# A change to a kernel

A Trainium2 kernel in raw Bass. Each change is traced through the code before it is run; then its result is given, and at the end why.

## The inputs

From the reference program:

~~~python
D_MODEL = 1024
BATCH = 1
SEQ = 512
DEPTH = 2
HEAD_DIM = 64
SB_HEADS = 4
MLA_HEADS = 4
RWKV_HEADS = 8
SB_WIDTH = SB_HEADS * HEAD_DIM
MLA_WIDTH = MLA_HEADS * HEAD_DIM
RWKV_WIDTH = RWKV_HEADS * HEAD_DIM
MIX_WIDTH = SB_WIDTH + MLA_WIDTH + RWKV_WIDTH
MLA_Q_LORA = 192
MLA_KV_LORA = 128
MLA_NOPE_DIM = 64
MLA_ROPE_DIM = 32
MLA_V_DIM = HEAD_DIM
ROPE_THETA = 10000.0
RWKV_DECAY_LORA = 64
RWKV_AAA_LORA = 64
RWKV_GATE_LORA = 128
RWKV_GN_EPS = 64e-5
SB_COLS = 3 * SB_WIDTH
MLA_COLS = MLA_Q_LORA + MLA_KV_LORA + MLA_ROPE_DIM
RWKV_COLS = 3 * RWKV_WIDTH + RWKV_DECAY_LORA + RWKV_AAA_LORA + RWKV_GATE_LORA
IN_COLS = SB_COLS + MLA_COLS + RWKV_COLS
D_FF = 2816
CONV_WIDTH = 3
Q_BLOCK = 128
LN_EPS = 1e-5
RMS_EPS = 1e-6
DEEPNORM_ALPHA = (2 * DEPTH) ** 0.25
DEEPNORM_BETA = (8 * DEPTH) ** -0.25
N_MIXERS = 2
N_LAYERS_A = (DEPTH + N_MIXERS - 1) // N_MIXERS
N_LAYERS_B = DEPTH // N_MIXERS
LRU_WIDTH = D_MODEL
LRU_HEADS = 4
CONV_WIDTH_2 = 4
LRU_C = 8.0
def setup_inputs(seed=0):
    out = dict(first_inputs(seed))
    for name, value in second_inputs(seed + 1).items():
        if name != "x":
            out[name + "_2"] = value
    return out
def setup_inputs(seed=0):
    import zlib
    import numpy as np
    out = dict(_drawn_inputs(seed))
    spreads = {}
    factors = {'mla_q_norm': 8.0,
     'mla_kv_norm': 8.0,
     'rwkv_w2': 8.0,
     'rwkv_a0': 7.211,
     'rwkv_k_k': 5.611,
     'rwkv_k_a': 4.78,
     'rwkv_gn_g': 8.0,
     'rwkv_gn_b': 8.0,
     'ffn_conv_b': 8.0,
     'norm_mix_g_2': 3.414,
     'lru_b_y_2': 8.0,
     'lru_b_in_2': 5.911,
     'lru_conv_b_2': 5.516,
     'lru_b_a_2': 8.0,
     'lru_b_x_2': 8.0,
     'lru_b_out_2': 22.199,
     'norm_ffn_g_2': 3.641,
     'pool_scale_2': 4.137}
    for name, (base, spread) in spreads.items():
        noise = np.random.default_rng([zlib.crc32(name.encode()), seed]).standard_normal(out[name].shape)
        drawn = base * np.exp(spread * noise) if base else spread * noise
        out[name] = __import__('jax').numpy.asarray(drawn.astype(out[name].dtype))
    for name, factor in factors.items():
        out[name] = (out[name] * factor).astype(out[name].dtype)
    return out
~~~

## The kernel

This version passes the check below. Parts that the changes do not touch are left out, as marked.

~~~python
from contextlib import ExitStack, contextmanager
import numpy as np
import concourse.bass as bass
from concourse import mybir
F32 = mybir.dt.float32
F32R = mybir.dt.float32r
BF16 = mybir.dt.bfloat16
I32 = mybir.dt.int32
ALU = mybir.AluOpType
ACT = mybir.ActivationFunctionType
AX_X = mybir.AxisListType.X
P = 128
S = 512
D = 1024
KT = D // P
CHUNK = KT * P
BLOCKS = S // P
DEPTH = 2
HD = 64
# ... lines 20 to 31 left out
C_MLA, C_SB, C_WAG = 0, 3, 9
C_UP, C_LORA = 11, 14
# ... lines 34 to 36 left out
C_WO = 26
C_FFN = []
# ... lines 39 to 57 left out
    def chunk(self, s, i=0):
        return self.pair0 * 2 + s + i * 2
    def landed(self, s, i=0):
        return (self.pair0 + s // 2 + i + 1) * 16
    def use(self, s, i=0):
        return self.bank(s, s % 2) + i
    def bank(self, s, parity):
        return self.use0[parity] + uses_before(s, parity, self.special, self.both)
def place1(layer):
    return Place(layer * (LC // 2), [layer * USES1[0], layer * USES1[1]], SPECIAL1,
                 BOTH1)
# ... lines 69 to 77 left out
    at, out = 0, {}
# ... lines 79 to 81 left out
    return out, at
# ... lines 83 to 89 stand in the diff
    c = np.zeros((P, NVC), np.float32)
    i, j = np.arange(P)[:, None], np.arange(P)[None, :]
    same = (i // HD) == (j // HD)
    def put(name, a, n=0):
        c[:, VC[name] + n:VC[name] + n + a.shape[1]] = a
    put("ident", (i == j))
    put("alpha", np.float32(ALPHA) * (i == j))
    put("neg_sb", np.where(j >= i, NEG, 0.0))
# ... lines 98 to 103 stand in the diff
    put("tri_incl", r <= t)
    put("upper_half", r < 32)
    put("lower_half", r >= 32)
# ... lines 107 to 124 left out
POOL_LOW = (1, 3, 5)
# ... lines 126 to 133 stand in the diff
def sums_before(k):
    return 2 + sum(SUMS[:k])
def sq_sums_before(k):
    return sum(SQ_SUMS[:k])
# ... lines 138 to 140 left out
def lows_before(k, turned=False):
    shared = len(POOL_LOW) * min(k, 3)
    return highs_before(k, turned) - shared
# ... lines 144 to 147 left out
def deferred_before(k):
    return sum(1 for d in DEFERRED if d < k)
# ... lines 150 to 154 left out
    def __init__(self, eng, sem, apart=None):
        self.eng, self.sem, self.base, self.n, self.apart = eng, sem, 0, 0, apart
# ... lines 157 to 159 left out
        wait = self.apart or type(self.eng).wait_ge
# ... lines 161 to 169 left out
def build(nc, x_in, stream, mod_stream, vecs1, vecs2, consts, bands, c_rows, out):
    ctx = ExitStack()
    with ctx:
# ... lines 173 to 175 left out
        def at(name, shape, offset, dt=F32):
            size = 4 * int(np.prod(shape[1:]))
            assert offset + size <= limit, (name, offset, size, limit)
            return nc.alloc_sbuf_tensor_at(name, shape, dt, offset=offset)
# ... lines 180 to 190 left out
        raw = sb("raw", [P, 2, CHUNK])
        wh = sb("wh", [P, 2, KT, P], F32R)
        wl = sb("wl", [P, 2, KT, P], F32R)
# ... lines 194 to 200 left out
        small = sb("small", [P, 16, 8])
        stat = sb("stat", [P, 4, 8])
        cc = sb("cc", [P, 4, 8])
        vcol = sb("vcol", [P, KT, 4], F32R)
        front_at = top[0]
        top[0] += 16384
        krv_at = top[0]
# ... lines 208 to 210 left out
        norm_sum = at("norm_sum", [P, S], krv_at)
        norm_sq = at("norm_sq", [P, S], krv_at + 2048)
        sq = at("sq", [P, 2, S], krv_at + 4096)
        nt = at("nt", [P, 2, S], krv_at + 12288)
        mean_t = at("mean_t", [P, S], krv_at + 8192)
# ... lines 216 to 221 stand in the diff
        r0 = top[0]
# ... lines 223 to 261 left out
        bl = rg("bl", [P, 2, 4, S])
# ... lines 263 to 279 left out
        lkT = rg("lkT", [P, 4, S])
# ... lines 281 to 289 left out
        pb = at("pb", [P, 2, 8, HD], decay_at)
# ... lines 291 to 297 left out
        hf = rg("hf", [P, 2, S])
        ua = rg("ua", [P, S + 4])
        cv = rg("cv", [P, S])
        gel = rg("gel", [P, S])
# ... lines 302 to 322 left out
        dbank = [ctx.enter_context(nc.psum_tensor(f"dense{i}", [P, S], F32)) for i in range(2)]
        aux = [ctx.enter_context(nc.psum_tensor(f"aux{i}", [P, S], F32)) for i in range(6)]
        def sem(name):
            return ctx.enter_context(nc.semaphore(name))
        def const(name, rows=slice(0, P), n=None, off=0):
            n = n if n is not None else dict(CONSTS)[name]
            return cst[rows, VC[name] + off:VC[name] + off + n]
        def vec(name, t, rows=slice(0, P)):
            return pv[rows, bass.ds(V1[name] + t, 1)]
# ... lines 332 to 338 left out
        hi_done = sem("hi_done")
        lo_done = sem("lo_done")
        pe_chunk = sem("pe_chunk")
        pe_half, hi_half, lo_half = sem("pe_half"), sem("hi_half"), sem("lo_half")
        bank_free = [sem("bank0_read"), sem("bank1_read")]
# ... lines 344 to 348 left out
        sq_ready, sums_tile, sums_pe = sem("sq_ready"), sem("sums_tile"), sem("sums_pe")
# ... lines 350 to 355 stand in the diff
        vtok_pe, vtok_ready = sem("vtok_pe"), sem("vtok_ready")
# ... lines 357 to 373 left out
        rkk_ready, bonus_pe, hats_ready = sem("rkk_ready"), sem("bonus_pe"), sem("hats_ready")
# ... lines 375 to 382 stand in the diff
        uw_pe, u_read0, u_read1 = sem("uw_pe"), sem("uw_read0"), sem("uw_read1")
# ... lines 384 to 386 left out
        wo_pe, sq_added = sem("wo_pe"), sem("sq_added")
# ... lines 388 to 397 left out
            sem("th_ready"), sem("a2_ready"), sem("m2_ready"), sem("m_ready"), sem("h_ready"))
# ... lines 399 to 405 stand in the diff
        NU = len(UNITS)
# ... lines 407 to 426 left out
        EXP_AT = range(16, 20)
# ... lines 428 to 434 stand in the diff
            pl = place1(k // 2)
            if k % 2:
                return bank_free[m % 2], pl.use(C_FFN[2][1] + m % 2, m // 2) + 1
            return bank_free[m % 2], pl.bank(C_WO + 5 + m // 2, m % 2)
# ... lines 439 to 505 left out
        def _(pe):
            def split_product(o, w, w_rows, k_rhs, first, last):
                (slot, cols), (h, l) = w, k_rhs
                a = wh[w_rows, slot].rearrange("p k m -> p (k m)")[:, cols:cols + P]
                b = wl[w_rows, slot].rearrange("p k m -> p (k m)")[:, cols:cols + P]
                pe.matmul(o, a, h, start=first, stop=False)
                pe.matmul(o, a, l, start=False, stop=False)
                return pe.matmul(o, b, h, start=False, stop=last)
# ... lines 514 to 548 left out
            def shared_low(tile_at, pool_at):
                def wait(k):
                    if k in POOL_LOW:
                        pe.wait_ge(xl_pool, pool_at + POOL_LOW.index(k) + 1)
                    else:
                        before = sum(1 for t in POOL_LOW if t < k)
                        pe.wait_ge(xl_ready, tile_at + k - before + 1)
                return wait
            def paired(pl, s, q, tile, order, h=xh, l=xl):
# ... lines 558 to 571 left out
                for j in range(2):
                    pe.wait_ge(lo_half, 2 * q + j + 1)
                    pe.wait_ge(bank_free[j], pl.use(s + j, 1))
                    for k in range(KT):
                        if k == 4:
                            pe.wait_ge(lo_done, pl.chunk(s + j, 1) + 1)
                        m = triple(s + j, k, h, l)
                    m.then_inc(pe_chunk, 1)
            def arriving(pl, s, q, count, tile, order=range(KT), h=xh, l=xl):
                paired(pl, s, q, tile, order, h, l)
                with pe.Fori(2, count // 2) as i:
# ... lines 583 to 590 stand in the diff
                    pe.wait_ge(sums_tile, sums_before(k) + 8)
                pe.matmul(aux[4 if square else 5][:], const("ones"),
                          norm_sq[:] if square else norm_sum[:], start=True, stop=True)\
                    .then_inc(sums_pe if square else mean_pe, 1)
# ... lines 595 to 603 stand in the diff
                        if half == 0:
                            pe.wait_ge(lo_done, pl.chunk(s + j) + 1)
# ... lines 606 to 633 stand in the diff
                                          (xh[:, t, :], xl[:, t, :]), t == 0, t == KT - 1)
                        if t == 3:
                            m.then_inc(pe_half, 1)
                        if t == KT - 1:
# ... lines 638 to 644 stand in the diff
                        m = triple(s + 2 + j, t)
# ... lines 646 to 652 stand in the diff
# ... lines 653 to 935 left out
            def inverses(L, pl):
# ... lines 937 to 963 left out
# ... lines 964 to 970 stand in the diff
# ... lines 971 to 997 left out
            def scan_chunks(L, b):
# ... lines 999 to 1005 stand in the diff
# ... lines 1006 to 1029 left out
                for p in range(4):
                    for e in range(2):
                        for c in range(2):
                            r, u = HALVES[c], uw[HALVES[c], s, 2 * p + e, 0, :]
# ... lines 1034 to 1040 stand in the diff
                            r = HALVES[c]
                            o = dbank[c][HALVES[e], p * HD:(p + 1) * HD]
                            m = pe.matmul(o, hats[r, 4, p, span(b, e)], lkT[r, p, span(b, e)],
# ... lines 1044 to 1079 left out
            for L in range(DEPTH):
                pl = place1(L)
                behind = 0
                if L == 0:
                    paired(pl, C_MLA, L * 2, in_turn(xl_ready, 0), range(KT))
# ... lines 1085 to 1091 stand in the diff
                for s in range(C_SB + 1 + behind, C_WAG + 1):
# ... lines 1093 to 1211 left out
            def pool_mix(g):
                pe.wait_ge(z_out, 4 * g + 4)
                for e in range(2):
# ... lines 1215 to 1218 left out
                    for s in range(BLOCKS):
                        z = z_tok[:, g, s, e * P:(e + 1) * P]
                        n = P if s == BLOCKS - 1 else P + 16
                        t = pe.matmul(o[:, s * P:s * P + n], z, band[:, 2 * g + (s == 0), 0:n],
                                      start=s == 0, stop=s == BLOCKS - 1, skip_group_check=True)
                    t.then_inc(pool_pe, 1)
# ... lines 1225 to 1231 stand in the diff
            norm_sums(6)
            pool_tokens(1)
            for j in range(2):
                pe.wait_ge(bank_free[j], pl.use(C_F1 + j))
# ... lines 1236 to 1238 left out
            pe.wait_ge(z_out, 4)
# ... lines 1240 to 1260 left out
        def _(act):
# ... lines 1262 to 1282 left out
            def rest(pl, s):
                slot = s % 2
                act.wait_ge(pe_chunk, pl.chunk(s) + 1)
                act.activation(wh[:, slot, 4:8].rearrange("p k m -> p (k m)"),
                               raw[:, slot, 4 * P:8 * P], ACT.Copy).then_inc(hi_done, 1)
            def square(k, m):
# ... lines 1289 to 1295 stand in the diff
                    act.wait_ge(sums_tile, sums_before(k) + m - 1)
                act.activation(sq[:, m % 2, :], x[:, m, :], ACT.Square).then_inc(sq_ready, 1)
            def squares(pl, k, s, m, i):
                act.wait_ge(bank_free[s % 2], pl.use(s, i) + 1)
                square(k, m)
            def norm_stats(k):
                act.wait_ge(var_ready, k + 1)
# ... lines 1303 to 1317 stand in the diff
                act.activation(vcol[:, :, 1], b, ACT.Copy).then_inc(vec_hi, 1)
            def ahead_hi(k, m, gain):
# ... lines 1320 to 1328 stand in the diff
                for m in range(KT):
                    act.wait_ge(n_mul, 8 * k + m + 1)
                    if k in IN_PLACE:
                        act.wait_ge(tile_used, 8 * in_place_before(k) + m + 1)
                    act.activation(xh[:, m, :], x[:, m, :], ACT.Identity, bias=vec(b, m))\
                        .then_inc(xh_ready, 1)
# ... lines 1335 to 1341 stand in the diff
                act.wait_ge(xl_ready, lows_before(k, True) + n + 1)
                act.activation(x[:, m, :], x[:, m, :], ACT.Identity, bias=vec(b, m))\
# ... lines 1344 to 1375 left out
            def projections(L, pl):
                behind = 2 if L and 1 in DEFERRED else 0
                if behind:
# ... lines 1379 to 1384 left out
                    for j in range(2):
                        rest(pl, C_MLA + 2 + j)
# ... lines 1387 to 1393 stand in the diff
                        shift_tile(1, n, "ln2_b")
                    act.wait_ge(vecs_ready, L + 1)
                else:
                    act.wait_ge(vecs_ready, L + 1)
                    early(pl, C_MLA, L * 2)
                    for j in range(2):
                        rest(pl, C_MLA + j)
                        act.activation(cq[:, j, :], dbank[j][:], ACT.Copy).then_inc(bank_free[j], 1)
# ... lines 1402 to 1608 left out
            def scan_chunks(L):
                act.wait_ge(inv_turned, L * 2 + 1)
                halves = XT[:].rearrange("q p (n t) -> q (p n) t", t=HD)
                act.activation(halves[:, :, 0:32], xT32[:], ACT.Copy,
                               scale=const("upper_half")).then_inc(xt_ready, 1)
                act.activation(halves[:, :, 32:64], xT32[:], ACT.Copy,
# ... lines 1615 to 1621 stand in the diff
                                   aux[2 + b % 2][:, 0:256].rearrange("q (h t) -> q h t", h=8),
                                   ACT.Copy, scale=const("lower_half")).then_inc(p_read, 1)
# ... lines 1624 to 1673 left out
            for L in range(DEPTH):
# ... lines 1675 to 1699 left out
                    turned_tiles(k, "ln1_b", pl, up, q)
# ... lines 1701 to 1705 left out
                for g, tiles in enumerate(GROUPS1):
                    up, down = C_FFN[g]
                    for i in range(tiles):
# ... lines 1709 to 1716 left out
                        else:
                            done(pl, up, i)
                        act.wait_ge(gel_ready, t)
# ... lines 1720 to 1726 stand in the diff
                        else:
                            src = TURNED[0] if early_chunks else dbank[0]
# ... lines 1729 to 1744 left out
                            shift_tile(k, i - 3, "ln1_b")
# ... lines 1746 to 1765 left out
            def modulated(k, bias, behind=None):
# ... lines 1767 to 1771 left out
                for m in range(KT):
                    act.wait_ge(n_mul, n0 + m + 1)
                    if behind is not None:
                        act.wait_ge(tile_used, 8 * in_place_before(k) + m + 1)
# ... lines 1776 to 1782 stand in the diff
# ... lines 1783 to 1785 left out
                act.activation(ua[:, 3:S + 3], dbank[j][:], ACT.Identity,
                               bias=vec2("b_in", m)).then_inc(bank_free[j], 1)
# ... lines 1788 to 1889 left out
            def ffn2(c0, q, k, lay, hid0, last):
# ... lines 1891 to 1902 left out
                def group(pg, h0, first, stats, end):
                    def up(i, j, src=dbank):
                        t = h0 + i * 2 + j
                        act.wait_ge(hf_ready, t)
# ... lines 1907 to 1913 stand in the diff
# ... lines 1914 to 1956 left out
# ... lines 1957 to 1963 stand in the diff
# ... lines 1964 to 1971 left out
        def _(dve):
            chain = Chain(dve, dve_chain)
            tt, stt, ts = dve.tensor_tensor, dve.scalar_tensor_tensor, dve.tensor_scalar
            MUL, ADD, SUB = ALU.mult, ALU.add, ALU.subtract
# ... lines 1976 to 1993 left out
            def rest(pl, s):
                slot = s % 2
                dve.wait_ge(hi_done, pl.chunk(s, 1) + 1)
                tt(wl[:, slot, 4:8].rearrange("p k m -> p (k m)"), raw[:, slot, 4 * P:8 * P],
                   wh[:, slot, 4:8].rearrange("p k m -> p (k m)").bitcast(F32), SUB)\
                    .then_inc(lo_done, 1)
            def refill(pl, s, i=0, more=True):
                if more:
                    prepare(pl.chunk(s, i) + 2, s % 2)
            def low(dst, src, hi, ready):
                tt(dst, src, hi.bitcast(F32), SUB).then_inc(ready, 1)
            def norm_scale(k, eps):
                dve.wait_ge(sums_pe, k + 1)
# ... lines 2007 to 2010 left out
# ... lines 2011 to 2017 stand in the diff
                else:
                    dve.wait_ge(sums_pe, k + 1)
# ... lines 2020 to 2029 stand in the diff
                    .then_inc(xl_ready, 1)
            def vec_split(g, b, value):
# ... lines 2032 to 2034 left out
                tt(vcol[:, :, 3], b, vcol[:, :, 1].bitcast(F32), SUB).then_inc(vec_ready, 1)
            def ahead_lo(k, m, gain):
                h, l = (xh, xl) if k in IN_PLACE else (hidh, hidl)
                dve.wait_ge(xh_ready, highs_before(k) + m + 1)
                stt(l[:, m, :], x[:, m, :], gain, h[:, m, :].bitcast(F32), MUL, SUB)\
# ... lines 2040 to 2059 stand in the diff
                elif m >= 6:
                    early_half(q + 1, m - 6)
            def turned_tiles(k, g, b, pl, s, q):
                early_half(q, 0)
                for m in range(3):
# ... lines 2065 to 2077 stand in the diff
                        centre(k, m + lead)
                    if m + 1 < KT:
                        scale(m + 1)
                    if m not in POOL_LOW:
                        dve.wait_ge(xh_ready, highs_before(k, True) + m + 1)
                        stt(xl[:, m, :], x[:, m, :], vec(b, m), xh[:, m, :].bitcast(F32), ADD, SUB)\
                            .then_inc(xl_ready, 1)
                    between(pl, s, q, m)
            def centred_tiles(k, g, b, high):
                lead = 3
                for m in range(lead):
                    centre(k, m)
                variance_tile(k)
                dve.wait_ge(rstd_ready, norms_scaled(k) + 1)
                def scale(m):
                    dve.wait_ge(centred_x, 8 * k + m + 1)
                    if m >= 2:
                        dve.wait_ge(n_aff, 8 * k + m - 1)
                        if high:
                            dve.wait_ge(xl_ready, lows_before(k) + m - 1
                                        - sum(1 for t in POOL_LOW if t < m - 1))
                    normal(m, vec(g, m), True)
                scale(0)
                for m in range(KT):
                    if m + lead < KT:
                        centre(k, m + lead)
                    if m + 1 < KT:
                        scale(m + 1)
                    if high and m not in POOL_LOW:
                        dve.wait_ge(xh_ready, highs_before(k) + m + 1)
                        shifted_low(m, vec(b, m))
# ... lines 2109 to 2342 left out
            def inverses(L):
# ... lines 2344 to 2350 stand in the diff
                    prod = outer[:, 0:n * w].rearrange("q (t j) -> q t j", j=w)
                    chain(tt(prod, mrow[:, k + 1:32, k:k + 1].to_broadcast([P, n, w]),
# ... lines 2353 to 2356 left out
                dve.transpose(xT32[:].rearrange("q n t -> q t n"), inv[:]).then_inc(inv_turned, 1)
# ... lines 2358 to 2465 left out
            for L in range(DEPTH):
# ... lines 2467 to 2475 left out
                ahead = k in DEFERRED
# ... lines 2477 to 2488 stand in the diff
                            dve.wait_ge(wo_pe, L * 8 + 4 + a + 1)
                        else:
# ... lines 2491 to 2514 stand in the diff
                        m = g * MODS + off + 2 * i + j - mod_late(L)
# ... lines 2516 to 2524 left out
                    for i in range(tiles):
# ... lines 2526 to 2548 left out
                        dve.wait_ge(pe_chunk, pl.chunk(up + 1, i) + 1)
                        dve.wait_ge(hidl_ready, t)
# ... lines 2551 to 2557 stand in the diff
                            tt(hf[:, 0, :], gel[:], src[:], MUL).then_inc(bank_free[1], 1)
# ... lines 2559 to 2780 left out
        def _(pool):
            chain = Chain(pool, pool_chain, wait_apart)
            for n, s in enumerate((mod_done, mod_done, sums_tile, sums_tile)):
                pool.memset(small[:, 14, n:n + 1], 0.0).then_inc(s, 1)
            pool.wait_ge(in_landed, 48)
            def clear_sums(k, ready, value, centred=False):
# ... lines 2787 to 2793 stand in the diff
                chain(pool.memset(norm_sq[:], 0.0))
            def low_parts(k):
                for n, m in enumerate(POOL_LOW):
# ... lines 2797 to 2802 stand in the diff
                        pool.wait_ge(*x_added(k, m))
# ... lines 2804 to 2811 stand in the diff
                    pool.wait_ge(sq_ready, 8 * k + m + 1)
                    pool.tensor_tensor(norm_sq[:], norm_sq[:], sq[:, m % 2, :], ALU.add)\
                        .then_inc(sq_added if k < 4 else sums_tile, 1)
            for L in range(DEPTH):
# ... lines 2816 to 2863 left out
# ... lines 2864 to 2871 stand in the diff
                for b in range(BLOCKS):
                    pool.wait_ge(prep_read, L * 36 + 8 + 2 * b + 2)
# ... lines 2874 to 2884 stand in the diff
# ... lines 2885 to 2975 left out
    at = 0
# ... lines 2977 to 3024 left out
~~~

## The check

Each version is built for the chip and then run in the instruction-level simulator with its race detector on. The run must end, and the outputs must be finite and agree with the reference within bounds. A version can fail by a data race, a semaphore race, a deadlock, NaN or inf, wrong values, a read of memory that it has not written, or a refusal by the build. The simulator fills memory that was never written with NaN and refuses most reads of bytes that still belong to an earlier tile. The race detector takes semaphore waits and drains, with what follows from them, as order. Queue order serves between TensorE's matmuls and transposes, except in the row-tile case below; on another engine it does not order a compute instruction's write after an earlier compute instruction's read, whatever the distance. It also counts as data races, when nothing orders them, two engines on one PSUM bank and 32-partition quadrant, reads included; two matmuls from different row tiles of one tiling mode into one bank and quadrant; and two Pool instructions in which different Q7 cores both read or both write the same 16 partitions, the cores being counted from each operand's start partition. A wait on an engine's compute instruction covers its earlier compute instructions. Most reads of SBUF or PSUM bytes last written under another tensor's name are refused, padding included.

## Change 1, to the kernel above

~~~diff
--- before.py
+++ after.py
@@ -83,7 +83,7 @@
 V1, NV1 = columns(LAYER_VECS)
 V2, NV2 = columns(VECS2)
 CONSTS = [("ident", 128), ("alpha", 128), ("neg_sb", 128), ("neg_mla", 128), ("heads", 128), ("ones", 128),
-          ("eye2", 64), ("tri", 64), ("tri_incl", 64), ("upper_half", 1),
+          ("fold", 2), ("eye2", 64), ("tri", 64), ("tri_incl", 64), ("upper_half", 1),
           ("lower_half", 1), ("rope", S), ("chunk_mask", S)]
 VC, NVC = columns(CONSTS)
 def constants():
@@ -98,6 +98,7 @@
     put("neg_mla", np.where(j > i, NEG, 0.0))
     put("heads", same)
     put("ones", np.ones((P, P)))
+    put("fold", i % 2 == j[:, 0:2])
     r, t = i % HD, np.arange(HD)[None, :]
     put("eye2", r == t)
     put("tri", r < t)
@@ -126,8 +127,8 @@
 DEFERRED = (0, 1, 2, 5)
 IN_PLACE = (1, 5)
 WIDE = (0, 1, 2, 3, 5)
-SUMS = (8, 8, 8, 8, 7, 8, 7, 0, 7)
-SQ_SUMS = (7, 8, 7, 8)
+SUMS = (0, 8, 0, 8, 7, 8, 7, 7, 7)
+SQ_SUMS = (14, 8, 14, 8)
 STAGE_NORM = (None, 0, 1, 2, 4, None, 5, 7)
 def norms_scaled(k):
     return k - (k > 6)
@@ -216,6 +217,7 @@
         rstd_t = at("rstd_t", [P, S], krv_at + 10240)
         var_t = at("var_t", [P, S], krv_at + 16384)
         ahead_t = at("ahead_t", [P, 2, S], krv_at + 18432)
+        rows_t = at("rows_t", [P, 2 * P], krv_at + 22528)
         wag_at = top[0]
         wag = sb("wag", [P, 2, S])
         st = at("st", [P, 4, 4, HD], wag_at)
@@ -350,6 +352,7 @@
         var_ready, sd_ready, stat_ready, rstd_ready = (sem("var_ready"), sem("sd_ready"),
                                                        sem("stat_ready"), sem("rstd_ready"))
         tile_used, ahead_ready = sem("tile_used"), sem("ahead_ready")
+        rows_read, cols_pe = sem("rows_read"), sem("cols_pe")
         mean_ready, mean_pe, centred_x = sem("mean_ready"), sem("mean_pe"), sem("centred_x")
         n_mul, n_aff, xl_pool = sem("n_mul"), sem("n_aff"), sem("xl_pool")
         shift_a = sem("shift_a")
@@ -375,8 +378,9 @@
         zero_ready, prep_pe, prep_read = sem("zero_ready"), sem("prep_pe"), sem("prep_read")
         diag_upper = sem("diag_upper")
         diag_copied = sem("diag_copied")
-        lb_masked, n_masked, lk_masked = sem("lb_masked"), sem("n_masked"), sem("lk_masked")
-        eye_ready, pb_zero, inv_turned = sem("eye_ready"), sem("pb_zero"), sem("inv_turned")
+        lbk_masked, n_masked = sem("lbk_masked"), sem("n_masked")
+        cleared, inv_turned = sem("cleared"), sem("inv_turned")
+        rstd_copied = sem("rstd_copied")
         rsum_ready = sem("rsum_ready")
         xt_ready, p_pe, p_read, q_pe, q_added = (sem("xt_ready"), sem("p_pe"), sem("p_read"),
                                                  sem("q_pe"), sem("q_added"))
@@ -399,7 +403,7 @@
         gx_ready, y_add = sem("gx_ready"), sem("y_add")
         band_landed, vec_hi, vec_ready = sem("band_landed"), sem("vec_hi"), sem("vec_ready")
         zshift_pe, zshift_ready = sem("zshift_pe"), sem("zshift_ready")
-        z_pe, z_out, pool_pe, sq_pe = sem("z_pe"), sem("z_out"), sem("pool_pe"), sem("sq_pe")
+        z_pe, z_out, pool_pe = sem("z_pe"), sem("z_out"), sem("pool_pe")
         out_tile, out_done = sem("out_tile"), sem("out_done")
         UNITS = [(kind, pair, i, e) for kind in ("sb", "mla") for pair in range(2)
                  for i in range(BLOCKS) for e in range(2)]
@@ -428,7 +432,8 @@
         OUT_AT = {30: 2, 31: 0}
         OUT_ORDER = (2, 0, 1, 3)
         MODS = 24
-        AHEAD, TURNED, COLS = (aux[0], aux[1]), (aux[3], aux[4]), aux[2]
+        AHEAD, TURNED, COLS = (aux[0], aux[1]), (aux[3], dbank[1]), aux[2]
+        MEAN, RSTD = aux[5], aux[4]
         def mod_late(L):
             return 4 if 2 * L in DEFERRED else 0
         def x_added(k, m):
@@ -583,8 +588,8 @@
                     for j in range(2):
                         dense(pl, s + j, i, h, l)
             def spread(k, square):
-                if k in (0, 2) and square:
-                    pe.wait_ge(sq_added, sq_sums_before(k) + 7)
+                if k in (0, 2):
+                    pe.wait_ge(sq_added, sq_sums_before(k) + (14 if square else 12))
                 elif k < 4 and square:
                     pe.wait_ge(sq_added, sq_sums_before(k) + 8)
                 else:
@@ -595,9 +600,6 @@
             def ahead_pair(pl, s, n, k):
                 h, l = (xh, xl) if k in IN_PLACE else (hidh, hidl)
                 low0, used0 = lows_before(k), 8 * in_place_before(k)
-                mine = slice(0, 4) if k < 4 else slice(1, 4, 2)
-                ours = slice(0, 2) if k < 4 else mine
-                n_hi = 4 if k < 4 else 2
                 pe.wait_ge(vec_ready, vecs_split(k))
                 for half in range(2):
                     for j in range(2):
@@ -606,28 +608,46 @@
                         for t in range(4 * half, 4 * half + 4):
                             if j == 0:
                                 pe.wait_ge(xl_ready, low0 + t + 1)
-                            split_product(AHEAD[j][:], ((s + j) % 2, t * P), slice(0, P),
-                                          (h[:, t, :], l[:, t, :]), t == 0, t == KT - 1)
-                            m = pe.matmul(COLS[:, 8 * j:8 * j + n_hi], wh[:, (s + j) % 2, t, :],
-                                          vcol[:, t, mine], start=t == 0 and j == 0, stop=False,
-                                          skip_group_check=True)
+                            m = split_product(AHEAD[j][:], ((s + j) % 2, t * P), slice(0, P),
+                                              (h[:, t, :], l[:, t, :]), t == 0, t == KT - 1)
                             if j == 1 and k in IN_PLACE:
                                 m.then_inc(tile_used, 1)
-                            m = pe.matmul(COLS[:, 8 * j:8 * j + 2], wl[:, (s + j) % 2, t, :],
-                                          vcol[:, t, ours], start=False, stop=t == KT - 1,
-                                          skip_group_check=True)
-                        m.then_inc(pe_half if half == 0 else pe_chunk, 1)
+                        if j == 0:
+                            m.then_inc(pe_half if half == 0 else pe_chunk, 1)
                         if half == 0 and j == 0 and k < 4:
                             spread(k, False)
+                    m = vector_rows(k, half)
+                    m.then_inc(pe_half if half == 0 else pe_chunk, 1)
                     if half == 0:
                         spread(k, True)
-            def turned_pair(pl, s, n, tile):
+            def vector_rows(k, half):
+                mine = slice(0, 4) if k < 4 else slice(1, 4, 2)
+                n = 4 if k < 4 else 2
+                for t in range(4 * half, 4 * half + 4):
+                    pe.matmul(COLS[0:n, 0:2 * P], vcol[:, t, mine], wh[:, :, t, :],
+                              start=t == 0, stop=False)
+                    m = pe.matmul(COLS[0:2, 0:2 * P], vcol[:, t, mine][:, 0:2], wl[:, :, t, :],
+                                  start=False, stop=t == KT - 1)
+                return m
+            def vector_columns(k):
+                pe.wait_ge(rows_read, deferred_before(k) + 1)
+                n, ones = (4, const("fold", slice(0, 4))) if k < 4 else \
+                    (2, const("ones", slice(0, 2), 2))
+                for j in range(2):
+                    m = pe.matmul(COLS[:, 256 + 2 * j:258 + 2 * j], rows_t[0:n, P * j:P * j + P],
+                                  ones, start=j == 0, stop=True, skip_group_check=True)
+                m.then_inc(cols_pe, 1)
+            def turned_pair(pl, s, n, k, tile):
                 q = halves(n)
                 for t in range(KT):
                     tile(t)
+                    if t == 3:
+                        vector_columns(k)
                     for j in range(2):
                         if t == 0:
                             pe.wait_ge(lo_half, 2 * q + j + 1)
+                            if j == 1:
+                                pe.wait_ge(bank_free[1], pl.use(s + 1) - 1)
                         if t == 4:
                             pe.wait_ge(lo_done, pl.chunk(s + j) + 1)
                         m = split_product(TURNED[j][:], ((s + j) % 2, t * P), slice(0, P),
@@ -638,7 +658,7 @@
                             m.then_inc(pe_chunk, 1)
                 for j in range(2):
                     pe.wait_ge(lo_half, 2 * (q + 1) + j + 1)
-                    pe.wait_ge(bank_free[j], pl.use(s + j, 1) - 2)
+                    pe.wait_ge(bank_free[j], pl.use(s + j, 1) - 2 + 2 * j)
                     for t in range(KT):
                         if t == 4:
                             pe.wait_ge(lo_done, pl.chunk(s + j, 1) + 1)
@@ -646,7 +666,7 @@
                     m.then_inc(pe_chunk, 1)
             def deferred(pl, s, n, k, count, tile):
                 ahead_pair(pl, s, n, k)
-                turned_pair(pl, s + 2, n, tile)
+                turned_pair(pl, s + 2, n, k, tile)
                 with pe.Fori(3, count // 2) as i:
                     for j in range(2):
                         dense(pl, s + j, i, xh, xl)
@@ -964,7 +984,7 @@
                 for _ in range(3):
                     pe.matmul(aux[0][:], const("ident"), cst[:, 0:S], start=True, stop=True)
                 pe.wait_ge(inv_turned, L * 2 + 2)
-                pe.wait_ge(pb_zero, L + 1)
+                pe.wait_ge(cleared, 2 * L + 2)
                 product(0)
                 mix_begin(L, pl, 5, 0)
                 product(1)
@@ -999,7 +1019,7 @@
                 k, s = L * 4 + b, b % 2
                 pe.wait_ge(u_read0, k + 1)
                 pe.wait_ge(u_read1, k + 1)
-                pe.wait_ge(lb_masked, k + 1)
+                pe.wait_ge(lbk_masked, 2 * k + 1)
                 pe.wait_ge(gz_read, k * 4)
                 for p in range(4):
                     for e in range(2):
@@ -1034,7 +1054,7 @@
                             o = dbank[c][HALVES[e], p * HD:(p + 1) * HD]
                             pe.matmul(o, u, bl[r, 1, p, span(b, e)], start=p == 0, stop=False,
                                       skip_group_check=True)
-                pe.wait_ge(lk_masked, k + 1)
+                pe.wait_ge(lbk_masked, 2 * k + 2)
                 for p in range(4):
                     for e in range(2):
                         for c in range(2):
@@ -1085,7 +1105,7 @@
                 elif 1 in DEFERRED:
                     behind = 2
                     ahead_pair(pl, C_MLA, L * 2, 1)
-                    turned_pair(pl, C_MLA + 2, L * 2, shared_low(lows_before(1, True), 3))
+                    turned_pair(pl, C_MLA + 2, L * 2, 1, shared_low(lows_before(1, True), 3))
                 else:
                     paired(pl, C_MLA, L * 2, shared_low(lows_before(1), 3), range(KT))
                 latent_sums(L)
@@ -1225,7 +1245,7 @@
             def pool_sums(m):
                 pe.wait_ge(sq_ready, 8 * 7 + m + 1)
                 add(1, sq[:, m % 2, :], m == 0, m == KT - 1)\
-                    .then_inc(sums_pe if m == KT - 1 else sq_pe, 1)
+                    .then_inc(sums_pe if m == KT - 1 else sums_tile, 1)
             pool_tokens(0)
             pe.wait_ge(vec_ready, vecs_split(4))
             pool_shift(0)
@@ -1289,7 +1309,7 @@
                 if m < 2:
                     act.wait_ge(sums_pe, k)
                 elif k in (0, 2):
-                    act.wait_ge(sq_added, sq_sums_before(k) + max(1, m - 2))
+                    act.wait_ge(sq_added, sq_sums_before(k) + max(3, 2 * m - 3))
                 elif k in (1, 3):
                     act.wait_ge(sq_added, sq_sums_before(k) + m - 1)
                 else:
@@ -1303,15 +1323,22 @@
                 act.activation(stat[:, 2, 0:4], stat[:, 2, 0:4], ACT.Sqrt).then_inc(sd_ready, 1)
             def mean_stats(k):
                 act.wait_ge(mean_pe, k + 1)
-                act.activation(mean_t[:], aux[5][:], ACT.Copy, scale=1.0 / D)\
+                act.activation(var_t[:], MEAN[:], ACT.Square, scale=1.0 / D)\
                     .then_inc(mean_ready, 1)
-                act.activation(var_t[:], aux[5][:], ACT.Square, scale=1.0 / D)\
-                    .then_inc(mean_ready, 1)
+                if k in DEFERRED:
+                    act.activation(mean_t[:], MEAN[:], ACT.Copy, scale=1.0 / D)\
+                        .then_inc(mean_ready, 1)
             def root_stats(k):
                 act.wait_ge(var_ready, k + 1)
                 act.activation(var_t[:], var_t[:], ACT.Ln).then_inc(sd_ready, 1)
                 act.wait_ge(sd_ready, k + 1)
-                act.activation(rstd_t[:], var_t[:], ACT.Exp, scale=-0.5).then_inc(rstd_ready, 1)
+                act.activation(RSTD[:], var_t[:], ACT.Exp, scale=-0.5).then_inc(rstd_ready, 1)
+                if k == 5:
+                    act.activation(rstd_t[:], var_t[:], ACT.Exp, scale=-0.5)\
+                        .then_inc(rstd_copied, 1)
+            def rows_out(k):
+                n = 4 if k < 4 else 2
+                act.activation(rows_t[0:n, :], COLS[0:n, 0:2 * P], ACT.Copy).then_inc(rows_read, 1)
             def vec_split(g, b):
                 if g is not None:
                     act.activation(vcol[:, :, 0], g, ACT.Copy, scale=-1.0)
@@ -1320,9 +1347,11 @@
                 dst = xh if k in IN_PLACE else hidh
                 act.activation(dst[:, m, :], x[:, m, :], ACT.Copy, scale=gain)\
                     .then_inc(xh_ready, 1)
-            def between(pl, s, q, m):
+            def between(pl, s, q, m, k):
                 if m in (0, 2):
                     rest(pl, s + m // 2)
+                    if m:
+                        rows_out(k)
                 elif m >= 6:
                     early_half(pl, s + 2, q + 1, m - 6)
             def turned_tiles(k, b, pl, s, q):
@@ -1335,7 +1364,7 @@
                     if m in POOL_LOW:
                         act.activation(x[:, m, :], x[:, m, :], ACT.Identity, bias=vec(b, m))\
                             .then_inc(n_aff, 1)
-                    between(pl, s, q, m)
+                    between(pl, s, q, m, k)
             OWN_LOW = tuple(m for m in range(KT) if m not in POOL_LOW)
             def shift_tile(k, n, b):
                 m = OWN_LOW[n]
@@ -1387,7 +1416,7 @@
                     for j in range(2):
                         act.wait_ge(ahead_ready, 2 * deferred_before(1) + j + 1)
                         act.activation(cq[:, j, :], ahead_t[:, j, :], ACT.Identity,
-                                       bias=small[:, 12, 4 * j + 1:4 * j + 2])\
+                                       bias=small[:, 12, 2 * j + 1:2 * j + 2])\
                             .then_inc(bank_free[j], 1)
                     act.activation(ckv[:], TURNED[0][:], ACT.Copy).then_inc(bank_free[0], 1)
                     for n in range(len(OWN_LOW)):
@@ -1615,7 +1644,7 @@
                                scale=const("lower_half")).then_inc(xt_ready, 1)
                 for b in range(BLOCKS):
                     act.wait_ge(p_pe, L * 4 + b + 1)
-                    act.wait_ge(pb_zero, L + 1)
+                    act.wait_ge(cleared, 2 * L + 2)
                     if b >= 2:
                         act.wait_ge(q_pe, L * 4 + b - 1)
                     act.activation(pb[:, b % 2, :, 0:32],
@@ -1720,7 +1749,7 @@
                         if early_chunks and i == 0:
                             act.wait_ge(ahead_ready, 2 * deferred_before(k) + 1)
                             act.activation(cv[:], ahead_t[:, 0, :], ACT.Identity,
-                                           scale=vec("conv2", 0), bias=small[:, 12, 2:3])
+                                           scale=vec("conv2", 0), bias=small[:, 12, 4:5])
                             act.wait_ge(conv_done, t)
                             act.activation(ua[:, 2:S + 2], ahead_t[:, 0, :], ACT.Identity,
                                            bias=small[:, 12, 1:2]).then_inc(bank_free[0], 1)
@@ -1776,7 +1805,7 @@
                     act.activation(xh[:, m, :], nt[:, m % 2, :], ACT.Identity,
                                    bias=bias(m)).then_inc(xh_ready, 1)
                     if behind is not None:
-                        between(*behind, m)
+                        between(*behind, m, k)
             act.wait_ge(fold_ready, 1)
             modulated(4, lambda m: mod[:, 0, m:m + 1])
             def conv_input(i, j):
@@ -1907,7 +1936,7 @@
                         if src is ahead_t:
                             act.wait_ge(ahead_ready, 2 * deferred_before(k) + j + 1)
                             act.activation(gel[:], ahead_t[:, j, :], ACT.Relu,
-                                           bias=small[:, 12, 4 * j + 1:4 * j + 2])\
+                                           bias=small[:, 12, 2 * j + 1:2 * j + 2])\
                                 .then_inc(bank_free[j], 1)
                         else:
                             act.activation(gel[:], src[j][:], ACT.Relu)\
@@ -1957,7 +1986,7 @@
             def pool_square(m):
                 act.wait_ge(y_add, 8 + m + 1)
                 if m >= 2:
-                    act.wait_ge(sq_pe, m - 1)
+                    act.wait_ge(sums_tile, sums_before(7) + m - 1)
                 act.activation(sq[:, m % 2, :], x[:, m, :], ACT.Square).then_inc(sq_ready, 1)
             pool_shift(0)
             norm_stats(6)
@@ -2011,7 +2040,7 @@
                 dve.reciprocal(inv, inv).then_inc(stat_ready, 1)
             def variance_tile(k):
                 if k < 4:
-                    dve.wait_ge(mean_ready, 2 * k + 2)
+                    dve.wait_ge(mean_ready, 2 * k + 1)
                     dve.wait_ge(sums_pe, k + 1)
                     chain(stt(var_t[:], aux[4][:], 1.0 / D, var_t[:], MUL, SUB))
                     ts(var_t[:], var_t[:], 0.0, LN_EPS, ALU.max, ADD).then_inc(var_ready, 1)
@@ -2020,10 +2049,10 @@
                     ts(var_t[:], aux[4][:], 1.0 / D, RMS_EPS, MUL, ADD).then_inc(var_ready, 1)
             def centre(k, m):
                 if m == 0:
-                    dve.wait_ge(mean_ready, 2 * k + 1)
-                tt(x[:, m, :], x[:, m, :], mean_t[:], SUB).then_inc(centred_x, 1)
+                    dve.wait_ge(mean_pe, k + 1)
+                stt(x[:, m, :], MEAN[:], -1.0 / D, x[:, m, :], MUL, ADD).then_inc(centred_x, 1)
             def normal(m, gain, wide):
-                stt(nt[:, m % 2, :], x[:, m, :], gain, rstd_t[:] if wide else aux[4][:], MUL, MUL)\
+                stt(nt[:, m % 2, :], x[:, m, :], gain, aux[4][:], MUL, MUL)\
                     .then_inc(n_mul, 1)
             def shifted_low(m, shift):
                 stt(xl[:, m, :], nt[:, m % 2, :], shift, xh[:, m, :].bitcast(F32), ADD, SUB)\
@@ -2040,20 +2069,21 @@
                     .then_inc(xl_ready, 1)
             def ahead_out(k, pl, s, j, also=None):
                 dve.wait_ge(pe_chunk, pl.chunk(s + j) + 1)
-                v = small[:, 12, 4 * j:4 * j + 4]
+                if j == 0:
+                    dve.wait_ge(cols_pe, deferred_before(k) + 1)
+                    chain(dve.tensor_copy(small[:, 12, 0:4], COLS[:, 256:260]))
+                    if also is not None:
+                        tt(small[:, 12, 4:5], small[:, 12, 1:2], also, MUL)
                 if k < 4:
-                    for n in range(2):
-                        t = column(v, n, 8 * j + n, 8 * j + 2 + n)
-                    chain(t)
-                    if also is not None:
-                        tt(v[:, 2:3], v[:, 1:2], also, MUL)
-                    chain(stt(ahead_t[:, j, :], mean_t[:], v[:, 0:1], AHEAD[j][:], MUL, ADD))
-                    tt(ahead_t[:, j, :], ahead_t[:, j, :], rstd_t[:], MUL).then_inc(ahead_ready, 1)
+                    if j == 0:
+                        dve.wait_ge(mean_ready, 2 * k + 2)
+                    chain(stt(ahead_t[:, j, :], mean_t[:], small[:, 12, 2 * j:2 * j + 1],
+                              AHEAD[j][:], MUL, ADD))
+                    tt(ahead_t[:, j, :], ahead_t[:, j, :], RSTD[:], MUL).then_inc(ahead_ready, 1)
                 else:
-                    column(v, 1, 8 * j, 8 * j + 1)
+                    if j == 0:
+                        dve.wait_ge(rstd_copied, 1)
                     tt(ahead_t[:, j, :], AHEAD[j][:], rstd_t[:], MUL).then_inc(ahead_ready, 1)
-            def column(v, n, a, b):
-                return ts(v[:, n:n + 1], COLS[:, a:a + 1], COLS[:, b:b + 1], None, ADD)
             def between(pl, s, q, m):
                 if m in (1, 3):
                     rest(pl, s + m // 2)
@@ -2065,13 +2095,13 @@
                     centre(k, m)
                 variance_tile(k)
                 early_half(q, 1)
-                lead = 5
+                lead = 6
                 for m in range(3, lead):
                     centre(k, m)
                 dve.wait_ge(rstd_ready, norms_scaled(k) + 1)
                 def scale(m):
                     dve.wait_ge(centred_x, 8 * k + m + 1)
-                    stt(x[:, m, :], x[:, m, :], vec(g, m), rstd_t[:], MUL, MUL).then_inc(n_mul, 1)
+                    stt(x[:, m, :], x[:, m, :], vec(g, m), RSTD[:], MUL, MUL).then_inc(n_mul, 1)
                 scale(0)
                 for m in range(KT):
                     if m + lead < KT:
@@ -2344,7 +2374,7 @@
                 flat = "q a b -> q (a b)"
                 dve.wait_ge(diag_copied, L * 4 + 4)
                 chain(dve.transpose(mrow[:].rearrange(flat), diag[:].rearrange(flat)))
-                dve.wait_ge(eye_ready, L + 1)
+                dve.wait_ge(cleared, 2 * L + 1)
                 chain(dve.tensor_copy(inv[:, 1:32, 0:1], mrow[:, 1:32, 0:1]))
                 for k in range(1, 31):
                     n, w = 31 - k, k + 1
@@ -2477,12 +2507,17 @@
                 if ahead:
                     vec_split(pv[:, V1["ln1_g"]:V1["ln1_g"] + 8],
                               pv[:, V1["ln1_b"]:V1["ln1_b"] + 8], vecs_split(k))
+                def tile_sum(m):
+                    if m > 1:
+                        dve.wait_ge(sq_added, sq_sums_before(k) + max(1, 2 * m - 4))
+                    tt(norm_sum[:] if m == KT - 1 else aux[3][:], x[:, m, :],
+                       x[:, 0, :] if m == 1 else aux[3][:], ADD).then_inc(sq_added, 1)
                 def square_sum(m):
                     dve.wait_ge(sq_ready, 8 * k + m + 1)
                     if m > 1:
-                        dve.wait_ge(sq_added, sq_sums_before(k) + m - 1)
-                    tt(norm_sq[:], sq[:, 0, :] if m == 1 else norm_sq[:], sq[:, m % 2, :], ADD)\
-                        .then_inc(sq_added, 1)
+                        dve.wait_ge(sq_added, sq_sums_before(k) + 2 * m - 1)
+                    tt(norm_sq[:] if m == KT - 1 else aux[4][:], sq[:, m % 2, :],
+                       sq[:, 0, :] if m == 1 else aux[4][:], ADD).then_inc(sq_added, 1)
                 for a in range(4):
                     for e in range(2):
                         if e == 0:
@@ -2491,24 +2526,20 @@
                             dve.wait_ge(pe_chunk, pl.chunk(C_WO + 4 + a) + 1)
                         m = 2 * a + e
                         tt(x[:, m, :], x[:, m, :], dbank[e][:], ADD).then_inc(bank_free[e], 1)
-                        if e and (ahead or a < 3):
-                            refill(pl, C_WO + 4 + a)
+                        if m:
+                            tile_sum(m)
                         if m >= 2:
                             square_sum(m - 1)
-                        if ahead and m:
+                        if m:
                             ahead_lo(k, m - 1, vec("ln1_g", m - 1))
                 square_sum(KT - 1)
-                if ahead:
-                    up = C_FFN[0][0]
-                    ahead_lo(k, KT - 1, vec("ln1_g", KT - 1))
-                    turned_tiles(k, "ln1_g", "ln1_b", pl, up, q)
-                    ahead_out(k, pl, up, 0, vec("conv2", 0))
-                    for j in range(2):
-                        rest(pl, up + 2 + j)
-                    ahead_out(k, pl, up, 1)
-                else:
-                    refill(pl, C_WO + 7)
-                    centred_tiles(k, "ln1_g", "ln1_b", True)
+                up = C_FFN[0][0]
+                ahead_lo(k, KT - 1, vec("ln1_g", KT - 1))
+                turned_tiles(k, "ln1_g", "ln1_b", pl, up, q)
+                ahead_out(k, pl, up, 0, vec("conv2", 0))
+                for j in range(2):
+                    rest(pl, up + 2 + j)
+                ahead_out(k, pl, up, 1)
                 for g, tiles in enumerate(GROUPS1):
                     up, down = C_FFN[g]
                     def mod_product(off, i, j):
@@ -2551,7 +2582,7 @@
                         dve.wait_ge(gel_ready, t + 1)
                         if early_chunks and i == 0:
                             dve.wait_ge(ahead_ready, 2 * deferred_before(k) + 2)
-                            stt(hf[:, 0, :], ahead_t[:, 1, :], small[:, 12, 5:6], gel[:], ADD, MUL)\
+                            stt(hf[:, 0, :], ahead_t[:, 1, :], small[:, 12, 3:4], gel[:], ADD, MUL)\
                                 .then_inc(bank_free[1], 1)
                         else:
                             src = TURNED[1] if early_chunks else dbank[1]
@@ -2787,7 +2818,6 @@
                 pool.wait_ge(sums_pe, k)
                 wait_apart(pool, ready, value)
                 if k in (0, 2):
-                    chain(pool.memset(norm_sum[:], 0.0))
                     return
                 if centred:
                     pool.memset(norm_sum[:], 0.0)
@@ -2797,6 +2827,12 @@
                     pool.wait_ge(n_aff, 8 * k + (n if k in DEFERRED else m) + 1)
                     pool.tensor_tensor(xl[:, m, :], x[:, m, :], xh[:, m, :].bitcast(F32),
                                        ALU.subtract).then_inc(xl_pool, 1)
+            def low_weights(n, slot):
+                pool.wait_ge(hi_done, n + 1)
+                pool.wait_ge(lo_done, n)
+                pool.tensor_tensor(wl[:, slot].rearrange("p k m -> p (k m)"), raw[:, slot, :],
+                                   wh[:, slot].rearrange("p k m -> p (k m)").bitcast(F32),
+                                   ALU.subtract).then_inc(lo_done, 1)
             def sum_tiles(k):
                 for m in range(SUMS[k]):
                     if k < 4:
@@ -2804,8 +2840,6 @@
                         pool.wait_ge(sums_tile, sums_before(k) + m)
                         pool.tensor_tensor(norm_sum[:], norm_sum[:], x[:, m, :], ALU.add)\
                             .then_inc(sums_tile, 1)
-                        if k in (0, 2):
-                            continue
                         pool.wait_ge(sq_added, sq_sums_before(k) + m)
                     else:
                         pool.wait_ge(sums_tile, sums_before(k) + m)
@@ -2864,8 +2898,8 @@
                 wait_apart(pool, mixl_ready, L * 8 + 4)
                 chain(pool.memset(inv[:], 0.0))
                 pool.memset(inv[:].rearrange("q a b -> q (a b)")[:, 0:1024:33], 1.0)\
-                    .then_inc(eye_ready, 1)
-                pool.memset(pb[:], 0.0).then_inc(pb_zero, 1)
+                    .then_inc(cleared, 1)
+                pool.memset(pb[:], 0.0).then_inc(cleared, 1)
                 def masked(t, b, name, ready):
                     v = t[:, :, block_at(b)].rearrange("q p (n t) -> q p n t", n=2)
                     pool.tensor_tensor(v, v, mask(name), ALU.mult).then_inc(ready, 1)
@@ -2874,11 +2908,13 @@
                     masked(nT, b, "tri", n_masked)
                 wait_apart(pool, inv_turned, L * 2 + 1)
                 for b in range(BLOCKS):
-                    masked(bl[:, 1], b, "tri_incl", lb_masked)
-                    masked(lkT, b, "tri_incl", lk_masked)
+                    masked(bl[:, 1], b, "tri_incl", lbk_masked)
+                    masked(lkT, b, "tri_incl", lbk_masked)
                 clear_sums(L * 2, mixl_ready, L * 8 + 8, True)
                 pool.memset(ua[:, 0:3], 0.0).then_inc(ua_zero, 1)
-                sum_tiles(L * 2)
+                for a in range(4):
+                    n = place1(L).chunk(C_WO + 6 + a)
+                    low_weights(n, a % 2)
                 low_parts(L * 2)
                 clear_sums(L * 2 + 1, n_aff, L * 16 + 8, True)
                 sum_tiles(L * 2 + 1)
~~~

### Trace

1. The hunks, in order.
- CONSTS gains `fold`, [P, 2]. `SUMS[0]` and `SUMS[2]` drop to 0 and `SUMS[7]` rises to 7. `SQ_SUMS` becomes (14, 8, 14, 8).
- `rows_t` is added at `krv_at + 22528`, with semaphores `rows_read`, `cols_pe` and `rstd_copied`. The mask and clear semaphores are merged, and `sq_pe` is removed.
- `TURNED[1]` moves from aux[4] to dbank[1]. `MEAN` = aux[5], `RSTD` = aux[4].
- PE: `spread` has new counts. `ahead_pair` sends the vector products to `vector_rows`, and `vector_columns` folds them. `turned_pair` has new bank waits. `pool_sums` increments `sums_tile`.
- ACT: square waits, `mean_stats`, `root_stats` (writes PSUM), `rows_out`, and new `small` columns.
- DVE: `centre` reads `MEAN`, `normal` reads aux[4], `ahead_out` is rewritten, `lead` is 6. `tile_sum` is new (aux[3]), `square_sum` uses aux[4], and `refill` leaves the loop.
- Pool: the tile sum for k = 0, 2 goes away and `low_weights` arrives.

2. Constants. `i % 2 == j[:, 0:2]` is [P, 2], so rows 0 and 2 select column 0 and rows 1 and 3 select column 1. `rows_t` starts where `ahead_t` ends (18432 + 2·512·4 = 22528) and takes 1024 bytes. The bound of the krv region is in left-out lines.

3. `sums_tile` counts. `sums_before(7)` = 2+0+8+0+8+7+8+7 = 40. PE adds m = 0..6 under `sums_tile`, giving 41..47, and `sums_before(8)` = 47. `pool_square(2)` waits for 41, the add of m = 0 that read `sq[:, 0]`. `pool_square(7)` waits for 46, the add of m = 5, which read `sq[:, 1]`. The counts agree.

4. `sq_added` counts for k = 0. The loop runs a = 0..3, e = 0..1.
- m = 1: `tile_sum(1)` gives 1.
- m = 2: `tile_sum(2)` gives 2, `square_sum(1)` gives 3.
- m = 4: `tile_sum(4)` gives 6, `square_sum(3)` gives 7.
- m = 7: `tile_sum(7)` gives 12, `square_sum(6)` gives 13. The trailing `square_sum(7)` gives 14.

`spread` waits for 12 and 14, so it gets `norm_sum` and `norm_sq` complete. ACT's `max(3, 2 * m - 3)` is 3 for m = 2, when `sq[:, 0]` has been read, and 11 for m = 7, which is `square_sum(5)`. `square_sum(m)` waits for 2m-1, its predecessor's increment. `tile_sum(m)` waits for `max(1, 2 * m - 4)`: 1 at m = 2, 4 at m = 4, 10 at m = 7, always `tile_sum(m - 1)`. The accumulator itself is ordered.

5. Is the other operand of `tile_sum` ordered? The loop body is:
`tt(x[:, m, :], x[:, m, :], dbank[e][:], ADD).then_inc(bank_free[e], 1)`
then `if m: tile_sum(m)`, which issues
`tt(norm_sum[:] if m == KT - 1 else aux[3][:], x[:, m, :], ...)`.
- m = 1: DVE writes `x[:, 1, :]` and increments bank_free[1]. `tile_sum(1)` skips its only wait because `m > 1` is false. The next DVE instruction reads `x[:, 1, :]`.
- m = 4: the write of `x[:, 4, :]` is followed by a wait for `sq_added` at base + 4, that is `tile_sum(3)`, which was issued before that write. It says nothing about the write.
- m = 7: the wait is for base + 10, `tile_sum(6)`, also issued before the write of `x[:, 7, :]`.

So no trip waits on the write it reads.

6. Could queue order on the Vector engine serve? The Trainium skill's VectorE page states that the pipeline flush does not make a same-engine read-after-write safe. It reports a following op reading the tail of the just-written tile as stale, and says that a semaphore is needed. One intervening DVE op also removed that effect on the chip, but here none intervenes. The check takes semaphore waits and drains as order and, between compute instructions of one engine, grants queue order only on TensorE, except in the row-tile case.

The kernel follows this elsewhere: `scale` waits for `centred_x` before reading `centre`'s result, `variance_tile` uses `chain(...)` between write and read, and Pool's sum waits on `x_added(k, m)` in `low_parts`-style lines.

7. Could another engine close it transitively? `ahead_lo` waits `xh_ready`, and ACT's product follows the write of x. But `ahead_lo(k, m - 1, ...)` comes after `tile_sum(m)` in the body and is for tile m-1. `square_sum(m - 1)` waits for the square of m-1, again later and for the earlier tile. Nothing precedes `tile_sum(m)` that depends on the write of tile m. The bank_free increment has waiters on other engines, but DVE does not wait on it here. In the old code the sum ran on Pool, away from the queue that writes x. Moving it to DVE without a wait leaves write and read unordered.

8. Wide vector path. `vector_rows` writes COLS[0:4, 0:256] with `start=t == 0`, fp32 256 columns = 1024 bytes, within one bank. The halves run t = 0..3 and 4..7 and accumulate. `rows_out` comes after `rest(pl, s + 1)`, which waits for the second chunk's `pe_chunk`, attached to the last `vector_rows` matmul. `vector_columns` waits `rows_read` before writing COLS[:, 256:260], and DVE waits `cols_pe`. For k = 5 there are 2 rows summed by ones, giving the same pair of biases in columns 1 and 3. This path closes.

9. PSUM reads. `centre` takes MEAN (PSUM) and x (SBUF). `scale` takes RSTD and x. `ahead_out` takes AHEAD with `mean_t`, then RSTD with `ahead_t`. Each has one PSUM tensor input, which is legal. ACT writes RSTD in fp32 after `var_ready`, so DVE's read of aux[4] is over, and readers wait `rstd_ready`. ACT's fp32 write into PSUM is legal. For k < 4, `ahead_out` also waits for the second `mean_ready`, which covers `mean_t`.

10. Merged counters. `cleared` counts two per layer: 2L+1 for `inv`, 2L+2 for `pb`. `lbk_masked` alternates bl then lkT, so block k needs 2k+1 and 2k+2, as the waits have it. `low_weights` waits `hi_done` n+1 and `lo_done` n. The matching ACT preparation is in left-out lines.

11. Weighing. The counters, column layout and operand rules hold in the printed lines. The one open access is `tile_sum`'s read of `x[:, m, :]` straight after the DVE write, from m = 1 in layer 0 on, with no wait on that write on any schedule. The forecast is that the race detector reports a data race on x between two Vector instructions. What could overturn it is a detector that grants Vector queue order to a read after a write, which the stated rules do not give.

Verdict before the run: it fails with a data race (chance of passing: 17 in 100).

### Result

The version failed with a data race.

~~~text
RaceCondition: Single-core race (core 0)
READ(x_50) without proper synchronization with prior op WRITE(x_50) which is DVE instruction #340, but this READ is only synchronized with DVE instructions through #335.
Prior Instruction I-13286 : DVE TensorTensor wait:S[pe_chunk]>=31 out=[dt.float32@x_50_set+512:[[4096, 128], [1, 512]]] in=[dt.float32@x_50_set+512:[[4096, 128], [1, 512]], dt.float32@dense1_set:[[512, 128], [1, 512]]] op=AluOpType.add  update:S[bank1_read]++1
Current Instruction I-13287 : DVE TensorTensor out=[dt.float32@aux3_set:[[512, 128], [1, 512]]] in=[dt.float32@x_50_set+512:[[4096, 128], [1, 512]], dt.float32@x_50_set:[[4096, 128], [1, 512]]] op=AluOpType.add  update:S[sq_added]++1
~~~

## Why change 1 failed

Another version passed the same check. Against the failing version (the hunks that bear on the fault; 6 others are left out):

~~~diff
--- before.py
+++ after.py
@@ -612,12 +612,10 @@
                                               (h[:, t, :], l[:, t, :]), t == 0, t == KT - 1)
                             if j == 1 and k in IN_PLACE:
                                 m.then_inc(tile_used, 1)
-                        if j == 0:
-                            m.then_inc(pe_half if half == 0 else pe_chunk, 1)
                         if half == 0 and j == 0 and k < 4:
                             spread(k, False)
                     m = vector_rows(k, half)
-                    m.then_inc(pe_half if half == 0 else pe_chunk, 1)
+                    m.then_inc(pe_half if half == 0 else pe_chunk, 2)
                     if half == 0:
                         spread(k, True)
             def vector_rows(k, half):
@@ -1323,11 +1321,9 @@
                 act.activation(stat[:, 2, 0:4], stat[:, 2, 0:4], ACT.Sqrt).then_inc(sd_ready, 1)
             def mean_stats(k):
                 act.wait_ge(mean_pe, k + 1)
-                act.activation(var_t[:], MEAN[:], ACT.Square, scale=1.0 / D)\
-                    .then_inc(mean_ready, 1)
-                if k in DEFERRED:
-                    act.activation(mean_t[:], MEAN[:], ACT.Copy, scale=1.0 / D)\
-                        .then_inc(mean_ready, 1)
+                act.activation(mean_t[:], MEAN[:], ACT.Copy, scale=1.0 / D).then_inc(mean_ready, 1)
+                act.wait_ge(mean_ready, 2 * k + 1)
+                act.activation(var_t[:], mean_t[:], ACT.Square).then_inc(mean_ready, 1)
             def root_stats(k):
                 act.wait_ge(var_ready, k + 1)
                 act.activation(var_t[:], var_t[:], ACT.Ln).then_inc(sd_ready, 1)
@@ -2049,7 +2045,7 @@
                     ts(var_t[:], aux[4][:], 1.0 / D, RMS_EPS, MUL, ADD).then_inc(var_ready, 1)
             def centre(k, m):
                 if m == 0:
-                    dve.wait_ge(mean_pe, k + 1)
+                    dve.wait_ge(mean_ready, 2 * k + 1)
                 stt(x[:, m, :], MEAN[:], -1.0 / D, x[:, m, :], MUL, ADD).then_inc(centred_x, 1)
             def normal(m, gain, wide):
                 stt(nt[:, m % 2, :], x[:, m, :], gain, aux[4][:], MUL, MUL)\
@@ -2509,13 +2503,14 @@
                               pv[:, V1["ln1_b"]:V1["ln1_b"] + 8], vecs_split(k))
                 def tile_sum(m):
                     if m > 1:
-                        dve.wait_ge(sq_added, sq_sums_before(k) + max(1, 2 * m - 4))
+                        dve.wait_ge(sq_added, sq_sums_before(k) + 2 * m - 3)
+                    dve.wait_ge(*x_added(k, m))
                     tt(norm_sum[:] if m == KT - 1 else aux[3][:], x[:, m, :],
                        x[:, 0, :] if m == 1 else aux[3][:], ADD).then_inc(sq_added, 1)
                 def square_sum(m):
                     dve.wait_ge(sq_ready, 8 * k + m + 1)
                     if m > 1:
-                        dve.wait_ge(sq_added, sq_sums_before(k) + 2 * m - 1)
+                        dve.wait_ge(sq_added, sq_sums_before(k) + 2 * m - 2)
                     tt(norm_sq[:] if m == KT - 1 else aux[4][:], sq[:, m % 2, :],
                        sq[:, 0, :] if m == 1 else aux[4][:], ADD).then_inc(sq_added, 1)
                 for a in range(4):
@@ -2526,11 +2521,10 @@
                             dve.wait_ge(pe_chunk, pl.chunk(C_WO + 4 + a) + 1)
                         m = 2 * a + e
                         tt(x[:, m, :], x[:, m, :], dbank[e][:], ADD).then_inc(bank_free[e], 1)
-                        if m:
-                            tile_sum(m)
                         if m >= 2:
                             square_sum(m - 1)
                         if m:
+                            tile_sum(m)
                             ahead_lo(k, m - 1, vec("ln1_g", m - 1))
                 square_sum(KT - 1)
                 up = C_FFN[0][0]
~~~

In the failing loop, `tt(x[:, m, :], x[:, m, :], dbank[e][:], ADD)` is followed directly by `tile_sum(m)`, which reads `x[:, m, :]`. At m = 1 the guard `if m > 1` skips its only wait. The message names this pair: I-13286 writes tile 1 (offset 512, `dense1`), I-13287 reads it with no wait, and the write is DVE #340 while the read is synchronized only through #335. Later trips wait on `sq_added` for `tile_sum(m - 1)`, issued before the write of tile m.

The check's rule decides: it takes waits and drains as order and, between compute instructions of one engine, grants queue order only on TensorE, except in the row-tile case. `dve.wait_ge(*x_added(k, m))` cures it by waiting for the add's own `bank_free` increment. `square_sum(m - 1)` now stands before `tile_sum(m)`, and `2 * m - 3` is the matching recount (`tile_sum(m)` yields 2m - 1).

In the original kernel Pool made this sum, after its own `pool.wait_ge(*x_added(k, m))`.

A chip might be harmed too: the Trainium skill's VectorE page measured the tail of a tile just written by one Vector instruction as stale in the next when no semaphore stands between them. Here the read starts at the tile's first column, a case that the page does not report, and no chip run tested this kernel.

The trace in hindsight. Steps 5 to 7 decided it. False or incomplete:
- Step 8, "This path closes": `vector_rows` reads `wh[:, :, t, :]`, both slots, after j = 0's `m.then_inc` on `pe_chunk` freed slot 0 for ACT's `rest`. The passing version signs off both with one increment of 2.
- Step 9, though its waits hold, never tested MEAN: after `mean_pe`, ACT's `mean_stats` and DVE's `centre` both read aux[5] unordered. The passing version makes `centre` wait `mean_ready`.
- Step 11, "The one open access": at least three were open; the run shows only the first.
- Step 6, "`low_parts`-style lines": that wait is in `sum_tiles`.

Steps 2 and 10 left doubts on unseen lines. The result settles that Vector queue order did not cover this read.

To carry over. When a sum moves onto the engine that writes its operand, check that a wait or an explicit drain covers that very write, not only the previous sum. When products that read both weight slots move behind a slot's release, or a second engine starts reading a PSUM bank, recheck those orders too.
